# MoE expert-weight ring: new arena layout for the slot buffers and an earlier load of the second group's last unit

A Trainium2 kernel in raw Bass, reviewed for correctness before it was run.

## The reference

~~~python
import jax, jax.numpy as jnp
from jax import lax
import numpy as np
D_MODEL = 2048
BATCH = 1
SEQ = 256
DEPTH = 1
DEC_BATCH = 8
DEC_SEQ = 4
PAST_LEN = 1024
PAGE_SIZE = 128
HEAD_DIM = 128
N_MIX_HEADS = D_MODEL // HEAD_DIM
MEM_HEADS = 4
FOX_HEADS = (N_MIX_HEADS - MEM_HEADS) // 2
HGRN_HEADS = N_MIX_HEADS - MEM_HEADS - FOX_HEADS
FOX_W = FOX_HEADS * HEAD_DIM
HGRN_W = HGRN_HEADS * HEAD_DIM
MEM_W = MEM_HEADS * HEAD_DIM
MIX_W = FOX_W + HGRN_W + MEM_W
IN_W = 3 * FOX_W + FOX_HEADS + 4 * HGRN_W + MEM_W
MEM_TOKENS = 256
Q_BLOCK = 128
HGRN_CHUNK = 64
N_GROUPS = 4
EXPERTS_PER_GROUP = 8
N_EXPERTS = N_GROUPS * EXPERTS_PER_GROUP
EXPERT_FF = D_MODEL // 4
TOP_K = 2
MOE_BLOCK = 128
EPS = 1e-6
FOX_FORGET_BIAS = 2.0
kernel_name = 'hymba_fox_hgrn2_hier_moe_step'
def rms_norm(x, g):
    xf = x.astype(jnp.float32)
    y = xf * lax.rsqrt(jnp.mean(xf * xf, axis=-1, keepdims=True) + EPS)
    return (y * g.astype(jnp.float32)).astype(x.dtype)
def project(xn, w_in, b_f, g_fq, g_fk, lb, g_mq):
    B, L, _ = xn.shape
    sizes = (FOX_W, FOX_W, FOX_W, FOX_HEADS, HGRN_W, HGRN_W, HGRN_W, HGRN_W)
    cuts, acc = [], 0
    for s in sizes:
        acc += s
        cuts.append(acc)
    fq, fk, fv, ff, hq, hf, hi, hg, mq = jnp.split(xn @ w_in, cuts, axis=-1)
    heads = lambda t, n: t.reshape(B, L, n, HEAD_DIM)
    fox_q = rms_norm(heads(fq, FOX_HEADS), g_fq)
    fox_k = rms_norm(heads(fk, FOX_HEADS), g_fk)
    fox_v = heads(fv, FOX_HEADS)
    fox_logf = jax.nn.log_sigmoid((ff + b_f).astype(jnp.float32))
    z = heads(hf, HGRN_HEADS).astype(jnp.float32)
    hgrn_logf = jnp.logaddexp(jnp.log(lb), jnp.log1p(-lb) + jax.nn.log_sigmoid(z))
    hgrn_k = -jnp.expm1(hgrn_logf)
    hgrn_q = jax.nn.silu(heads(hq, HGRN_HEADS)) * HEAD_DIM ** -0.5
    hgrn_v = heads(hi, HGRN_HEADS)
    mem_q = rms_norm(heads(mq, MEM_HEADS), g_mq)
    return fox_q, fox_k, fox_v, fox_logf, hgrn_q, hgrn_k, hgrn_v, hgrn_logf, hg, mem_q
def fox_attend(q, k, v, c_q, c_k, q_pos, k_pos):
    s = jnp.einsum('bqhd,bkhd->bhqk', q, k).astype(jnp.float32) * HEAD_DIM ** -0.5
    s = s + (jnp.swapaxes(c_q, 1, 2)[..., :, None] - jnp.swapaxes(c_k, 1, 2)[..., None, :])
    s = jnp.where(k_pos[None, :] <= q_pos[:, None], s, -jnp.inf)
    p = jax.nn.softmax(s, axis=-1).astype(v.dtype)
    return jnp.einsum('bhqk,bkhd->bqhd', p, v)
def fox_prompt(q, k, v, logf):
    B, S, H, Dh = q.shape
    nb = S // Q_BLOCK
    c = jnp.cumsum(logf, axis=1)
    k_pos = jnp.arange(S)
    qb = jnp.moveaxis(q.reshape(B, nb, Q_BLOCK, H, Dh), 1, 0)
    cb = jnp.moveaxis(c.reshape(B, nb, Q_BLOCK, H), 1, 0)
    def block(args):
        i, q_i, c_i = args
        q_pos = i * Q_BLOCK + jnp.arange(Q_BLOCK)
        return fox_attend(q_i, k, v, c_i, c, q_pos, k_pos)
    o = lax.map(block, (jnp.arange(nb), qb, cb))
    return jnp.moveaxis(o, 0, 1).reshape(B, S, H, Dh)
def hgrn2_chunked(q, k, v, logf, S0):
    B, L, H, Dk = q.shape
    out_dtype, st_dtype = v.dtype, S0.dtype
    q, k, v, logf = (a.astype(jnp.float32) for a in (q, k, v, logf))
    C = HGRN_CHUNK if L % HGRN_CHUNK == 0 else L
    n = L // C
    to_chunks = lambda a: jnp.moveaxis(a.reshape(B, n, C, *a.shape[2:]), 1, 0)
    tri = jnp.tril(jnp.ones((C, C), bool))[None, :, :, None, None]
    def step(S, inp):
        qc, kc, vc, gc = inp
        b = jnp.cumsum(gc, axis=1)
        o_inter = jnp.einsum('bthk,bhkv->bthv', qc * jnp.exp(b), S)
        diff = b[:, :, None] - b[:, None, :]
        decay = jnp.exp(jnp.where(tri, diff, -jnp.inf))
        A = jnp.einsum('bthk,btshk,bshk->bhts', qc, decay, kc)
        o_intra = jnp.einsum('bhts,bshv->bthv', A, vc)
        b_last = b[:, -1]
        S_new = S * jnp.exp(b_last)[..., None] + jnp.einsum(
            'bshk,bshv->bhkv', kc * jnp.exp(b_last[:, None] - b), vc)
        return S_new, o_inter + o_intra
    S_fin, o = lax.scan(step, S0.astype(jnp.float32),
                        (to_chunks(q), to_chunks(k), to_chunks(v), to_chunks(logf)))
    o = jnp.moveaxis(o, 0, 1).reshape(B, L, H, -1)
    return o.astype(out_dtype), S_fin.astype(st_dtype)
def memory_kv(mem, g_mem, w_mkv, g_mk):
    B, M, _ = mem.shape
    mk, mv = jnp.split(rms_norm(mem, g_mem) @ w_mkv, 2, axis=-1)
    mk = rms_norm(mk.reshape(B, M, MEM_HEADS, HEAD_DIM), g_mk)
    return mk, mv.reshape(B, M, MEM_HEADS, HEAD_DIM)
def memory_attend(q, mk, mv):
    s = jnp.einsum('bqhd,bmhd->bhqm', q, mk).astype(jnp.float32) * HEAD_DIM ** -0.5
    p = jax.nn.softmax(s, axis=-1).astype(mv.dtype)
    return jnp.einsum('bhqm,bmhd->bqhd', p, mv)
def merge_heads(fox_o, hgrn_o, hg, mem_o, g_hn, w_out):
    B, L = fox_o.shape[:2]
    hgrn_o = rms_norm(hgrn_o, g_hn).reshape(B, L, HGRN_W) * jax.nn.silu(hg)
    cat = jnp.concatenate([fox_o.reshape(B, L, FOX_W), hgrn_o, mem_o.reshape(B, L, MEM_W)], axis=-1)
    return cat @ w_out
def expert_dispatch(x, expert, gate, w_gate, w_up, w_down):
    T, D = x.shape
    A = T * TOP_K
    n_blocks = -(-(A + N_EXPERTS * (MOE_BLOCK - 1)) // MOE_BLOCK)
    cap = n_blocks * MOE_BLOCK
    flat_e = expert.reshape(A)
    flat_t = jnp.repeat(jnp.arange(T, dtype=jnp.int32), TOP_K)
    flat_g = gate.reshape(A)
    order = jnp.argsort(flat_e)
    e_sorted = flat_e[order]
    counts = jnp.zeros((N_EXPERTS,), jnp.int32).at[flat_e].add(1)
    padded = (counts + MOE_BLOCK - 1) // MOE_BLOCK * MOE_BLOCK
    pad_start = jnp.cumsum(padded) - padded
    start = jnp.cumsum(counts) - counts
    dest = pad_start[e_sorted] + jnp.arange(A, dtype=jnp.int32) - start[e_sorted]
    slot_tok = jnp.full((cap,), T, jnp.int32).at[dest].set(flat_t[order])
    slot_gate = jnp.zeros((cap,), jnp.float32).at[dest].set(flat_g[order])
    block_first = jnp.arange(n_blocks, dtype=jnp.int32) * MOE_BLOCK
    block_e = jnp.minimum(jnp.searchsorted(jnp.cumsum(padded), block_first, side='right'), N_EXPERTS - 1)
    x_pad = jnp.concatenate([x, jnp.zeros((1, D), x.dtype)], axis=0)
    def run(args):
        e, tok = args
        xb = x_pad[tok]
        return (jax.nn.silu(xb @ w_gate[e]) * (xb @ w_up[e])) @ w_down[e]
    y = lax.map(run, (block_e, slot_tok.reshape(n_blocks, MOE_BLOCK))).reshape(cap, D)
    y = y * slot_gate[:, None].astype(y.dtype)
    return jnp.zeros((T + 1, D), y.dtype).at[slot_tok].add(y)[:T]
def hier_moe(xn, w_rg, b_rg, w_re, b_re, w_gate, w_up, w_down):
    B, L, D = xn.shape
    T = B * L
    x = xn.reshape(T, D)
    g_logits = (x @ w_rg + b_rg).astype(jnp.float32)
    g_sel = jnp.argmax(g_logits, axis=-1)
    g_prob = jnp.take_along_axis(jax.nn.softmax(g_logits, axis=-1), g_sel[:, None], axis=1)
    e_logits = (x @ w_re + b_re).astype(jnp.float32).reshape(T, N_GROUPS, EXPERTS_PER_GROUP)
    e_in = jnp.take_along_axis(e_logits, g_sel[:, None, None], axis=1)[:, 0]
    top_v, top_i = lax.top_k(e_in, TOP_K)
    gate = g_prob * jax.nn.softmax(top_v, axis=-1)
    expert = (g_sel[:, None] * EXPERTS_PER_GROUP + top_i).astype(jnp.int32)
    return expert_dispatch(x, expert, gate, w_gate, w_up, w_down).reshape(B, L, D)
def setup_inputs(seed: int = 0) -> dict:
    key = jax.random.key(seed)
    ks = iter(jax.random.split(key, 40))
    nrm = lambda shape, scale=1.0: jax.random.normal(next(ks), shape, jnp.float32) * scale
    gain = lambda shape: 1.0 + 0.02 * nrm(shape)
    n_pages = PAST_LEN // PAGE_SIZE
    n_used = DEC_BATCH * n_pages
    n_pool = n_used + max(1, n_used // 4)
    page_table = jax.random.permutation(next(ks), n_pool)[:n_used].reshape(DEC_BATCH, n_pages).astype(jnp.int32)
    return {
        'x_prompt': nrm((BATCH, SEQ, D_MODEL)),
        'x_sample': nrm((DEC_BATCH, DEC_SEQ, D_MODEL)),
        'cache_fox_k': nrm((DEPTH, n_pool, PAGE_SIZE, FOX_HEADS, HEAD_DIM)),
        'cache_fox_v': nrm((DEPTH, n_pool, PAGE_SIZE, FOX_HEADS, HEAD_DIM)),
        'cache_fox_logf': jax.nn.log_sigmoid(FOX_FORGET_BIAS + nrm((DEPTH, n_pool, PAGE_SIZE, FOX_HEADS))),
        'cache_mem_k': nrm((DEPTH, DEC_BATCH, MEM_TOKENS, MEM_HEADS, HEAD_DIM)),
        'cache_mem_v': nrm((DEPTH, DEC_BATCH, MEM_TOKENS, MEM_HEADS, HEAD_DIM)),
        'state_hgrn': nrm((DEPTH, DEC_BATCH, HGRN_HEADS, HEAD_DIM, HEAD_DIM), 0.5),
        'page_table': page_table,
        'mem_prompt': nrm((BATCH, MEM_TOKENS, D_MODEL)),
        'g_attn_norm': gain((DEPTH, D_MODEL)),
        'w_in': nrm((DEPTH, D_MODEL, IN_W), D_MODEL ** -0.5),
        'b_fox_f': FOX_FORGET_BIAS + 0.1 * nrm((DEPTH, FOX_HEADS)),
        'g_fox_q': gain((DEPTH, HEAD_DIM)),
        'g_fox_k': gain((DEPTH, HEAD_DIM)),
        'lb_logits': nrm((DEPTH + 1, HGRN_W), 0.1),
        'g_hgrn_out': gain((DEPTH, HEAD_DIM)),
        'g_mem_norm': gain((DEPTH, D_MODEL)),
        'w_mem_kv': nrm((DEPTH, D_MODEL, 2 * MEM_W), D_MODEL ** -0.5),
        'g_mem_q': gain((DEPTH, HEAD_DIM)),
        'g_mem_k': gain((DEPTH, HEAD_DIM)),
        'w_out': nrm((DEPTH, MIX_W, D_MODEL), MIX_W ** -0.5),
        'g_ffn_norm': gain((DEPTH, D_MODEL)),
        'w_router_group': nrm((DEPTH, D_MODEL, N_GROUPS), D_MODEL ** -0.5),
        'b_router_group': nrm((DEPTH, N_GROUPS), 0.01),
        'w_router_expert': nrm((DEPTH, D_MODEL, N_EXPERTS), D_MODEL ** -0.5),
        'b_router_expert': nrm((DEPTH, N_EXPERTS), 0.01),
        'w_gate_e': nrm((DEPTH, N_EXPERTS, D_MODEL, EXPERT_FF), D_MODEL ** -0.5),
        'w_up_e': nrm((DEPTH, N_EXPERTS, D_MODEL, EXPERT_FF), D_MODEL ** -0.5),
        'w_down_e': nrm((DEPTH, N_EXPERTS, EXPERT_FF, D_MODEL), EXPERT_FF ** -0.5),
    }
def reference(x_prompt, x_sample, cache_fox_k, cache_fox_v, cache_fox_logf, cache_mem_k, cache_mem_v,
              state_hgrn, page_table, mem_prompt, g_attn_norm, w_in, b_fox_f, g_fox_q, g_fox_k,
              lb_logits, g_hgrn_out, g_mem_norm, w_mem_kv, g_mem_q, g_mem_k, w_out, g_ffn_norm,
              w_router_group, b_router_group, w_router_expert, b_router_expert,
              w_gate_e, w_up_e, w_down_e):
    Bp = x_prompt.shape[0]
    Bd, L = x_sample.shape[:2]
    P = page_table.shape[1] * cache_fox_k.shape[2]
    lbs = jnp.cumsum(jax.nn.softmax(lb_logits.astype(jnp.float32), axis=0), axis=0)
    hp, hs = x_prompt, x_sample
    fkp, fvp, flp, hsp, mkp, mvp, fks, fvs, fls, hss = ([] for _ in range(10))
    for l in range(DEPTH):
        lb = lbs[l].reshape(HGRN_HEADS, HEAD_DIM)
        fq, fk, fv, flf, hq, hk, hv, hlf, hg, mq = project(
            rms_norm(hp, g_attn_norm[l]), w_in[l], b_fox_f[l], g_fox_q[l], g_fox_k[l], lb, g_mem_q[l])
        fox_o = fox_prompt(fq, fk, fv, flf)
        S0 = jnp.zeros((Bp, HGRN_HEADS, HEAD_DIM, HEAD_DIM), jnp.float32)
        hgrn_o, S_p = hgrn2_chunked(hq, hk, hv, hlf, S0)
        mk, mv = memory_kv(mem_prompt, g_mem_norm[l], w_mem_kv[l], g_mem_k[l])
        mem_o = memory_attend(mq, mk, mv)
        hp = hp + merge_heads(fox_o, hgrn_o, hg, mem_o, g_hgrn_out[l], w_out[l])
        hp = hp + hier_moe(rms_norm(hp, g_ffn_norm[l]), w_router_group[l], b_router_group[l],
                           w_router_expert[l], b_router_expert[l], w_gate_e[l], w_up_e[l], w_down_e[l])
        fkp.append(fk); fvp.append(fv); flp.append(flf); hsp.append(S_p); mkp.append(mk); mvp.append(mv)
        fq, fk, fv, flf, hq, hk, hv, hlf, hg, mq = project(
            rms_norm(hs, g_attn_norm[l]), w_in[l], b_fox_f[l], g_fox_q[l], g_fox_k[l], lb, g_mem_q[l])
        k_all = jnp.concatenate([cache_fox_k[l][page_table].reshape(Bd, P, FOX_HEADS, HEAD_DIM), fk], axis=1)
        v_all = jnp.concatenate([cache_fox_v[l][page_table].reshape(Bd, P, FOX_HEADS, HEAD_DIM), fv], axis=1)
        lf_past = cache_fox_logf[l][page_table].reshape(Bd, P, FOX_HEADS).astype(jnp.float32)
        c_all = jnp.cumsum(jnp.concatenate([lf_past, flf], axis=1), axis=1)
        c_all = c_all - c_all[:, -1:]
        fox_o = fox_attend(fq, k_all, v_all, c_all[:, P:], c_all, P + jnp.arange(L), jnp.arange(P + L))
        hgrn_o, S_s = hgrn2_chunked(hq, hk, hv, hlf, state_hgrn[l])
        mem_o = memory_attend(mq, cache_mem_k[l], cache_mem_v[l])
        hs = hs + merge_heads(fox_o, hgrn_o, hg, mem_o, g_hgrn_out[l], w_out[l])
        hs = hs + hier_moe(rms_norm(hs, g_ffn_norm[l]), w_router_group[l], b_router_group[l],
                           w_router_expert[l], b_router_expert[l], w_gate_e[l], w_up_e[l], w_down_e[l])
        fks.append(fk); fvs.append(fv); fls.append(flf); hss.append(S_s)
    return (hp, hs,
            jnp.stack(fkp), jnp.stack(fvp), jnp.stack(flp), jnp.stack(hsp), jnp.stack(mkp), jnp.stack(mvp),
            jnp.stack(fks), jnp.stack(fvs), jnp.stack(fls), jnp.stack(hss))
_drawn_inputs = setup_inputs
def setup_inputs(seed=0):
    import zlib
    import numpy as np
    out = dict(_drawn_inputs(seed))
    spreads = {}
    factors = {'g_fox_q': 14.61,
     'g_fox_k': 8.123,
     'g_hgrn_out': 11.51,
     'g_mem_norm': 2.795,
     'g_mem_q': 8.0,
     'g_mem_k': 2.946,
     'b_router_group': 28.227,
     'b_router_expert': 18.03,
     'g_ffn_norm': 3.879,
     'cache_fox_logf': 2.779}
    for name, (base, spread) in spreads.items():
        noise = np.random.default_rng([zlib.crc32(name.encode()), seed]).standard_normal(out[name].shape)
        drawn = base * np.exp(spread * noise) if base else spread * noise
        out[name] = __import__('jax').numpy.asarray(drawn.astype(out[name].dtype))
    for name, factor in factors.items():
        out[name] = (out[name] * factor).astype(out[name].dtype)
    return out
~~~

## The kernel before

This version passed the check below.

Parts that the change does not touch are left out, as marked.

~~~python
from contextlib import ExitStack
import concourse.bass as bass
from concourse import mybir
D = 2048
P = 128
KC = D // P
SEQ = 256
NB, NL = 8, 4
NS = NB * NL
T = SEQ + NS
TILES = [(0, P), (P, P), (SEQ, NS)]
MEM = 256
HF, HG, HM = 6, 6, 4
FW, MW = HF * P, HM * P
IN_W = 7 * FW + HF + MW
FF_COL = 3 * FW
NPG, PG = 8, 128
POOL = 80
PAST = NPG * PG
KEYS = PAST + NS
CH = 16
NCH = SEQ // CH
NE, NG, EPG = 32, 4, 8
FFW = 512
FB = FFW // P
EPS = 1e-6
SCALE = float(P) ** -0.5
NEG = -1.0e30
HQ, HFG, HI, HGT, FQ, FK, FV, MQ = 0, 6, 12, 18, 24, 30, 36, 42
NBLK = 46
NN = HF + HF + HM + HM + HG
SLOTS = 32
XQ = P // SLOTS
QUADS = NE // XQ
GROUPS = 6
FRONT = 4480
GPQ = GROUPS - 1
RING = 7
RING_DONE = [128 * QUADS] * 3 + [0] * 3
def build(nc, x_prompt, x_sample, cache_fox_k, cache_fox_v, cache_fox_logf, cache_mem_k, cache_mem_v,
# ... lines 41 to 46 left out
    ALU, ACT, AX = mybir.AluOpType, mybir.ActivationFunctionType, mybir.AxisListType
# ... lines 48 to 52 left out
    w_out_d = w_out[0].rearrange("(k p) n -> p k n", p=P)
    w_gate_r = w_gate_e[0].rearrange("e (q p k) n -> e q p k n", q=2, p=P)
    w_up_r = w_up_e[0].rearrange("e (q p k) n -> e q p k n", q=2, p=P)
    w_down_r = w_down_e[0].rearrange("e (q p k) n -> e q p k n", q=2, p=P)
# ... lines 57 to 65 left out
    with ctx:
        ctx.enter_context(nc.allow_non_contiguous_dma(reason="small vectors and column blocks"))
        def sb(name, shape, dt=f32):
            return ctx.enter_context(nc.sbuf_tensor(name, shape, dt))
        def sem(name):
            return ctx.enter_context(nc.semaphore(name))
# ... lines 72 to 91 left out
        G_ATT, G_MEM, G_FFN = cols[:, 0:KC], cols[:, KC:2 * KC], cols[:, 2 * KC:3 * KC]
# ... lines 93 to 106 left out
        RAW = 0
        CAT = RAW + NBLK * T
        MRAW = CAT + KC * T
        MTOK = MRAW + 8 * MEM
        TOK = MTOK + 2 * 1024
        WORK = TOK + 9 * FW
# ... lines 113 to 125 left out
        WEND = WORK + KC * T + 2 * KC * 384 + KC * HF
# ... lines 127 to 129 left out
            return view(TOK + n * 2 * T, 2, T)
        gQ, gF, gV, gO, gKT, gTmp = (heads2(n) for n in range(6))
        gW = [heads2(6), heads2(7)]
        gQW = [heads2(8), heads2(9)]
        gS = view(TOK + 10 * 2 * T, 160)
        decays = sb("decays", [P, HG, NCH + NB])
        front = sb("front", [P, FRONT])
        front_at = [0]
        def in_front(rows, *dims):
            n = 1
            for d in dims:
                n *= d
            a = front[0:rows, front_at[0]:front_at[0] + n]
            front_at[0] += n
            assert front_at[0] <= FRONT
            if len(dims) == 2:
                return a.rearrange("p (a b) -> p a b", b=dims[1])
            if len(dims) == 3:
                return a.rearrange("p (a b c) -> p a b c", b=dims[1], c=dims[2])
            return a
        vpar = view(TOK, 2, 2, FW)
        vsam = view(TOK + 4 * FW, FW)[0:NS]
        states = view(TOK + 5 * FW, NCH, P)
        vmask = [view(TOK + 5 * FW + NCH * P + n * 4 * P, 4, P) for n in range(2)]
        ff_strips = view(TOK + 5 * FW + NCH * P, T)
        s_in = [view(MTOK + n * NB * P, NB, P) for n in range(2)]
        ktil = in_front(P, 3, P)
        parity = sb("parity", [P, 2])
        strip_sum = sb("strip_sum", [P, 32])
        probs = view(RAW, 2, SEQ)
        probsT = view(RAW + 2 * SEQ, 2, 2, P)
        kpage = [view(TOK + (6 + g) * FW, FW) for g in range(3)] + [view(RAW + 1024 + g * FW, FW) for g in range(5)]
        vpage = [[view(WORK + (4 + g) * FW, FW) for g in range(NPG)],
                 [view(MTOK + 5 * MEM + g * FW, FW) for g in range(6)] + [view(RAW + FV * T + g * FW, FW) for g in range(2)]]
        keysT = view(WORK + 12 * FW, HF, PAST)
        dprob = view(WORK + 12 * FW + HF * PAST, 256 + NS)
        same_row = view(WORK + 12 * FW + HF * PAST + 256 + NS, P)
        mk_in = view(MRAW, 2, MW)
        mv_in = view(MRAW + 2 * MW, 2, MW)
        mkeysT = view(MRAW + 4 * MW, HM, MEM)
        mprob = view(MRAW + 4 * MW + HM * MEM, MEM)
        dprobT = view(4864, 5, P)
        dout = view(4864 + 5 * P, FW + P)
        wo_slot = [view(o, KC, 256) for o in (RAW, WORK, WORK + 4096)]
        attnT = view(WORK + 9216, 2, T)
        h_tok = view(TOK, 3, D)
        UNIT = 4096
        LATE, LATE_END = 5 * UNIT, TOK
        HSC = TOK + 3 * D
        YT = HSC + 3 * D
        UNIT5 = YT + KC * T
        FREE = UNIT5 + UNIT
        UNIT_AT = (UNIT, 2 * UNIT, UNIT5, 0, 3 * UNIT, 4 * UNIT)
        whole = [view(o, UNIT) for o in UNIT_AT] + [front[:, 0:UNIT]]
        YB = (0, 1, 6, 7)
        def group_unit(g, x):
            if x < 2:
                return whole[(0, 1, 4)[(2 * g + x) % 3]]
            return whole[((2, 5), (3, 6))[x - 2][g % 2]]
        h_scaled = view(HSC, 3, D)
        def in_halves(a):
            return a.rearrange("t (q p k) -> t q k p", q=2, p=P)
        def by_half(a):
            return a.rearrange("t (q k p) -> t q k p", q=2, p=P)
        xgT = view(YT, KC, P)
        yslot = view(YT + KC * P, D)
        hT = view(FREE, FB, P)
        hS = view(FREE + FB * P, FFW)
        pick_tok = view(FREE + 2 * FB * P, 3, XQ, SLOTS)
        pick_gate = view(FREE + 2 * FB * P + 3 * P, 3, XQ, SLOTS)
        w_rt = view(FREE, KC, NG + NE)
        xgain = view(FREE + KC * (NG + NE), 2, T)
        gate_slot = view(FREE + 2 * FB * P + 6 * P, T)
        g_ffn_r = sb("g_ffn_r", [P, KC])
        def late(*dims):
            nonlocal LATE
            n = 1
            for d in dims:
                n *= d
            LATE += n
            assert LATE <= LATE_END
            return view(LATE - n, *dims)
        logits = late(3, NG + NE)
        b_rt = late(NG + NE)[0:1]
        rw = late(3, 2 * NE)
        gates = late(3, NE)
        choice = late(3, 2, NE)
        c1g = late(3, NE)
        slot_of = late(3, NE)
        iota1 = late(SLOTS)
        over = late(3, NE)
        chosen = over
        n_over = late(2)
        lgT = xgain[0:NG + NE, 0, :]
        ssq_part = late(3, KC)
        sq_out = late(P)
        b_all = late(NG + NE)
        overflow = sb("overflow", [P, 1], i32)
        g_xnT = view(YT, KC, T)
        g_hT = view(HSC, FB, T)
        gbc = view(HSC + FB * T, T)
        gcol = view(FREE, 3, P)
        g_hS = view(FREE + 3 * P, 2, T)
        wg_u = [whole[n].rearrange("p (k n) -> p k n", k=KC) for n in (0, 2)]
        wu_u = [whole[n].rearrange("p (k n) -> p k n", k=KC) for n in (1, 3)]
        wd_u = [whole[n].rearrange("p (k n) -> p k n", k=FB) for n in (4, 5)]
        PARTS = [(t, c) for t in range(3) for c in range(4)]
        LAST_PARTS = [(t, c) for c in range(4) for t in range(3)]
        GPARTS = [(u, t, c) for u in range(2) for t in range(3) for c in range(2)]
        NPART = len(PARTS)
        assert NPART == len(GPARTS)
        HTF = [(t, c, 4) for t in range(2) for c in range(0, KC, 4)] + [(2, 0, KC)]
        HT_FILLS = len(HTF)
        def ht_out(f):
            t, c, m = HTF[f]
            return PS[:, 4 * (f % 2), :].rearrange("p (c t) -> p c t", c=m)[:, :, 0:TILES[t][1]]
        q_fox = sb("q_fox", [P, HF * 36])
        q_mem = sb("q_mem", [P, HM, 32])
        part_max = sb("part_max", [P, 1])
        row_min = sb("row_min", [1, P])
        inv = sb("inv", [P, 2])
        mix = sb("mix", [P, HF + HM, NL])
# ... lines 252 to 270 left out
        PS = ctx.enter_context(nc.psum_tensor("PS", [P, 8, 512], f32))
# ... lines 272 to 321 left out
        ht_drained = sem("ht_drained")
        lg_filled = sem("lg_filled")
        bias_filled = sem("bias_filled")
        lgT_set = bias_filled
# ... lines 326 to 328 left out
        unit_in = [sem(f"unit_in{n}") for n in range(6)]
        group_in = unit_in[0:3]
        moe_prep = sem("moe_prep")
        rank_filled = sem("rank_filled")
# ... lines 333 to 417 left out
        NORM = [(mem_tok_in[:, 0], P, 3), (mem_tok_in[:, 1], P, 4),
                (x_tok[:, 0], P, 0), (x_tok[:, 1], P, 1), (x_tok[:, 2], NS, 2)]
        FILLS = [(n, c, 4) for n in range(4) for c in range(0, KC, 4)] + [(4, 0, KC)]
# ... lines 421 to 423 left out
        NORMS = [(raw[:, FQ + h, :], T, 0) for h in range(HF)] + [(raw[:, FK + h, :], T, 1) for h in range(2)] + \
                [(mraw[:, h, :], MEM, 3) for h in range(HM)] + [(raw[:, FK + h, :], T, 1) for h in range(2, HF)]
        NA = len(NORMS)
        NORMS += [(cat[:, 6 + h, :], T, 4) for h in range(HG)]
        NB0 = len(NORMS)
        NORMS += [(raw[:, MQ + h, :], T, 2) for h in range(HM)]
        assert NN == len(NORMS) and NA == 16
        SUMS = [range(4 * q, 4 * q + 4) for q in range(4)] + [range(NA, NA + 4), range(NA + 4, NA + 6), range(NB0, NN)]
        SLOT = [n % 8 for n in range(NA)] + [0, 1, 2, 3, 4, 5] + [6, 7, 0, 1]
        STRIP = [n % 4 for n in range(NA)] + [0, 1, 2, 3, 0, 1] + [0, 1, 2, 3]
        ROW = [n // 4 for n in range(NA)] + [0, 0, 0, 0, 1, 1] + [2, 2, 2, 2]
        SPREAD = [range(4 * q, 4 * q + 4) for q in range(4)] + [range(n, n + 2) for n in (NB0, NB0 + 2, NA, NA + 2, NA + 4)]
# ... lines 436 to 440 left out
        TOKF = memory_fills(4) + memory_fills(0) + by_token_fills(ktok, FK)[0:2] + by_token_fills(vtok, FV) + by_token_fills(ktok, FK)[2:6]
        NTF = len(TOKF)
        TOKB = [6, 7] * 6 + [7] * 4
        KU = 14
# ... lines 445 to 453 left out
        UNITS = [(True, h, qb) for h in range(HF) for qb in range(2)] + \
                [(False, h, qb) for h in range(HM) for qb in range(2)]
        NU = len(UNITS)
# ... lines 457 to 459 left out
        ORDER = [3, 4, 5, 0, 1, 2]
        LAST = [FK + h for h in range(HF)] + [FV + h for h in range(HF)] + [MQ + h for h in range(HM)] + [HGT + h for h in range(HG)]
        NLAST = len(LAST)
        LAST0 = 8 + 4 * 6
        NFILL = LAST0 + NLAST
        STEP_AT = [(12, 14)] + [(n, k) for n in range(13, 18) for k in (4, 11)] + \
# ... lines 466 to 469 left out
        def _(sp):
# ... lines 471 to 526 left out
            sp.wait_ge(ptrow_in, 16)
            def load_key_page(b, g, first=False):
                page = sp.value_load(ptab_row[0:1, ds(b * NPG + g, 1)], min_val=0, max_val=POOL - 1)
                if not first:
                    sp.wait_ge(kt_filled, b * KU + (3 * (g // 2) + 3 - KU))
                sp.dma_start(kpage[g], k_pages[ds(page, 1)].rearrange("g t n -> t (g n)")).then_inc(k_in[g], 16)
            def load_mem_keys(b, first=False):
                if not first:
                    sp.wait_ge(kt_filled, b * KU)
                sp.dma_start(mk_in, cache_mem_k[0][ds(b, 1)].rearrange("b (a t) h d -> t (b a) (h d)", t=P)).then_inc(mk_loaded, 16)
# ... lines 537 to 553 left out
            for n in (1, 2):
                sp.dma_start(wo_slot[n], w_out_d[:, :, n * 256:(n + 1) * 256]).then_inc(wo_in[n], 16)
            assert no == N_ROWS_OUT
            sp.wait_ge(out_done, 16 * no)
            for t, (t0, n) in enumerate(TILES):
                sp.dma_start(h_tok[0:n, t, :], x_tok_d[t]).then_inc(x_again, 16)
            sp.dma_start(b_rt[:, 0:NG], b_router_group).then_inc(rt_in, 16)
            sp.dma_start(b_rt[:, NG:NG + NE], b_router_expert).then_inc(rt_in, 16)
            sp.dma_start(w_rt[:, :, 0:NG], w_rg_d).then_inc(rt_in, 16)
            sp.dma_start(w_rt[:, :, NG:NG + NE], w_re_d).then_inc(rt_in, 16)
            for n in range(3, 8):
                sp.wait_ge(wo_filled, 2 * (n - 2))
                sp.dma_start(wo_slot[n % 3], w_out_d[:, :, n * 256:(n + 1) * 256]).then_inc(wo_in[n % 3], 16)
            def load_unit(p, g, x):
                src = (w_gate_r, w_up_r, w_down_r)[g // 2]
                sp.dma_start(group_unit(g, x).rearrange("p (k n) -> p k n", n=src.shape[4]),
                             src[ds(p * XQ + x, 1), g % 2].rearrange("e p k n -> p (e k) n")).then_inc(group_in[g % 3], 16)
            def load_last_unit(x):
                sp.dma_start(group_unit(GROUPS - 1, x)[:, 0:D], w_down_q[(QUADS - 1) * XQ + x, 2]).then_inc(group_in[2], 16)
            def load_last_columns():
                for c in range(4):
                    cols = slice(c * 512, (c + 1) * 512)
                    for x in range(XQ):
                        sp.dma_start(group_unit(GROUPS - 1, x)[:, D + c * 512:D + (c + 1) * 512],
                                     w_down_q[(QUADS - 1) * XQ + x, 3, :, cols]).then_inc(last_in[c], 16)
            def ring_loads(p, last=False):
                for g in range(GROUPS):
                    for x in (0, 2, 3, 1):
                        if x == 1:
                            if g == 0:
                                sp.wait_ge(yst_filled, p * 4)
                            else:
                                sp.wait_ge(units_used, p * GPQ + g)
                        if last and g == GROUPS - 1:
                            load_last_unit(x)
                        else:
                            load_unit(p, g, x)
                if last:
                    load_last_columns()
            def load_first(g, x):
                sp.dma_start(group_unit(g, x).rearrange("p (k n) -> p k n", n=FFW), w_gate_r[x, g]).then_inc(group_in[g % 3], 16)
            for x in range(3):
                load_first(0, x)
            load_first(1, 3)
            sp.wait_ge(wo_filled, 14)
            load_first(0, 3)
            sp.wait_ge(h_added, 3 * KC)
            for x in (0, 2):
                load_first(1, x)
            sp.wait_ge(units_used, 1)
            load_unit(0, 1, 1)
            for g in range(2, GROUPS):
                for x in (0, 2, 3, 1):
                    if x == 1:
                        sp.wait_ge(units_used, g)
                    load_unit(0, g, x)
            with sp.Fori(0, QUADS - 2) as i:
                ring_loads(i + 1)
            ring_loads(QUADS - 1, True)
            def expert_loads(e, first=False):
                for c in range(2):
                    cols = slice(c * 256, (c + 1) * 256)
                    if not first:
                        sp.wait_ge(mg_filled, e * 4 + (2 * c - 2))
                    for q in range(2):
                        sp.dma_start(wg_u[c][:, 8 * q:8 * q + 8, :],
                                     w_gate_r[ds(e, 1), q, :, :, cols].rearrange("e p k n -> p (e k) n")).then_inc(unit_in[2 * c], 16)
                    if not first:
                        sp.wait_ge(mu_filled, e * 4 + (2 * c - 2))
                    for q in range(2):
                        sp.dma_start(wu_u[c][:, 8 * q:8 * q + 8, :],
                                     w_up_r[ds(e, 1), q, :, :, cols].rearrange("e p k n -> p (e k) n")).then_inc(unit_in[2 * c + 1], 16)
                for c in range(2):
                    cols = slice(c * 1024, (c + 1) * 1024)
                    if not first:
                        sp.wait_ge(md_filled, e * NPART + (6 * c - 5))
                    sp.dma_start(wd_u[c], w_down_d[ds(e, 1), :, :, cols].rearrange("e p k n -> p (e k) n")).then_inc(unit_in[4 + c], 16)
            sp.wait_ge(overflow_set, 1)
            n_past = sp.value_load(overflow[0:1, 0:1], min_val=0, max_val=2 * T)
            with sp.If(n_past > 0):
                sp.wait_ge(ht_filled, KC + HT_FILLS)
                expert_loads(0, True)
                with sp.Fori(0, NE - 1) as e:
                    expert_loads(e + 1)
                sp.wait_ge(part_added, (QUADS + NE) * NPART)
            for n, (t, c) in enumerate(LAST_PARTS):
                w = TILES[t][1]
                sp.wait_ge(part_added, (QUADS - 1) * NPART + n + 1)
                sp.dma_start(y_tok_d[t][:, c * 512:(c + 1) * 512], h_tok[0:w, t, c * 512:(c + 1) * 512]).then_inc(h_out, 16)
            sp.wait_ge(h_out, 16 * NPART)
        @block.gpsimd
        def _(pool):
            n_set = 0
            def fill(ap, v):
                nonlocal n_set
                pool.memset(ap, v).then_inc(consts_set, 1)
                n_set += 1
            def pick(ap, op, value, base, pattern, cm):
                nonlocal n_set
                pool.wait_ge(consts_set, n_set)
# ... lines 654 to 741 left out
        def _(act):
# ... lines 743 to 980 left out
            def pair_act(p, last=False):
# ... lines 982 to 985 left out
                act.wait_ge(g_filled, p + 1)
                act.activation(gate_slot[:, :], PS[:, 7, 0:T], ACT.Copy).then_inc(g_copied, 1)
                for n in range(4) if last else (0, 2):
                    act.wait_ge(yst_filled, p * 4 + (n + 1))
# ... lines 990 to 995 left out
            with act.If(n_past > 0):
                with act.Fori(0, NE) as e:
                    act.wait_ge(g_filled, e + (QUADS + 1))
                    act.activation(gbc[:, :], PS[:, 6, 0:T], ACT.Copy).then_inc(g_copied, 1)
                    for j in range(FB):
                        act.wait_ge(mg_filled, e * 4 + (j + 1))
                        act.wait_ge(hs_done, e * 4 + (j + 1))
                        act.activation(g_hS[:, j % 2, :], PS[:, j % 2, 0:T], ACT.Silu).then_inc(pair_silu, 1)
        @block.vector
        def _(dve):
# ... lines 1006 to 1071 left out
            S_OFF = [0, 64, 112, 144]
# ... lines 1073 to 1299 left out
            def block_gain(n):
                dve.wait_ge(ht_filled, n + 1)
                if n >= 2:
                    dve.wait_ge(lg_filled, n - 1)
                dve.tensor_scalar(xgain[:, n % 2, :], PS[:, 5 + n % 2, 0:T], G_FFN[:, n:n + 1], None, ALU.mult).then_inc(ht_drained, 1)
            dve.wait_ge(d_ot, NB)
# ... lines 1306 to 1319 left out
            block_gain(KC - 1)
            dve.wait_ge(lg_filled, KC)
            dve.tensor_copy(lgT, PS[0:NG + NE, 4, 0:T]).then_inc(lgT_set, 1)
            dve.wait_ge(h_ssq, 3 * KC)
# ... lines 1324 to 1326 left out
            dve.wait_ge(h_rstd, 3)
            dve.wait_ge(lg_filled, KC + 1)
            for t, (t0, w) in enumerate(TILES):
                ins = dve.scalar_tensor_tensor(out=logits[0:w, t, :], in0=PS[0:w, 7, 64 + t * 64:64 + t * 64 + NG + NE],
# ... lines 1331 to 1334 left out
            def bc(a, n):
                return a.to_broadcast([P, 3, n])
            first = rw[:, :, 40:48]
            for n in range(EPG):
                ins = dve.memset(first[:, :, n:n + 1], float(EPG - n))
            step(ins)
            def one_hot(out, x, m, tmp):
                n = x.shape[2]
                step(dve.tensor_reduce(m, x, AX.X, ALU.max))
                step(dve.tensor_tensor(out, x, bc(m, n), ALU.is_equal))
                step(dve.tensor_tensor(out, out, first[:, :, 0:n], ALU.mult))
                step(dve.tensor_reduce(tmp, out, AX.X, ALU.max))
                step(dve.tensor_tensor(out, out, bc(tmp, n), ALU.is_equal))
# ... lines 1348 to 1369 left out
            dve.wait_ge(rank_filled, 1)
            dve.tensor_copy(iota1, PS[:, 5, 128:128 + SLOTS])
            for t, (t0, w) in enumerate(TILES):
                ins = dve.tensor_tensor(slot_of[0:w, t, :], chosen[0:w, t, :], PS[0:w, 5, t * NE:(t + 1) * NE], ALU.mult)
# ... lines 1374 to 1388 left out
            def pick_pair(p):
                for t in range(3):
                    ins = dve.tensor_tensor(pick_tok[:, t, :, :], iota1.rearrange("p (a s) -> p a s", a=1).to_broadcast([P, XQ, SLOTS]),
                                            slot_of[:, t, ds(p * XQ, XQ)].rearrange("p (x a) -> p x a", a=1).to_broadcast([P, XQ, SLOTS]),
                                            ALU.is_equal)
                ins.then_inc(picked_set, 1)
            def gathered_out(p, parts=range(4)):
                for c in parts:
                    dve.wait_ge(xg_filled, p * 4 + (c + 1))
                    dve.tensor_tensor(xgT[:, 4 * c:4 * c + 4, :], PS[:, 2 + c, :].rearrange("p (c s) -> p c s", s=P),
                                      g_ffn_r[:, 4 * c:4 * c + 4].rearrange("p (c a) -> p c a", a=1).to_broadcast([P, 4, P]),
                                      ALU.mult).then_inc(xg_drained, 1)
            def pair_dve(p, first=False, last=False):
                if not first:
                    dve.wait_ge(g_filled, p)
                dve.wait_ge(picked_set, p + 1)
                for t in range(3):
                    ins = dve.tensor_tensor(pick_gate[:, t, :, :], pick_tok[:, t, :, :],
                                            gates[:, t, ds(p * XQ, XQ)].rearrange("p (x a) -> p x a", a=1).to_broadcast([P, XQ, SLOTS]), ALU.mult)
                ins.then_inc(pg_set, 1)
                if not last:
# ... lines 1410 to 1425 left out
            gate_values()
            step(dve.tensor_scalar(over, slot_of, float(SLOTS), None, ALU.is_gt))
            step(dve.tensor_reduce(n_over[:, 0:1], over.rearrange("p t e -> p (t e)"), AX.X, ALU.add))
            dve.tensor_tensor(over, over, gates, ALU.mult).then_inc(slots_set, 1)
# ... lines 1430 to 1432 left out
            gathered_out(0, range(1, 4))
            pair_dve(0, first=True)
            with dve.Fori(0, QUADS - 2) as i:
                pair_dve(i + 1)
# ... lines 1437 to 1439 left out
            with dve.If(n_past > 0):
# ... lines 1441 to 1450 left out
                with dve.Fori(0, NE) as e:
                    dve.wait_ge(g_filled, e + QUADS)
                    dve.tensor_copy(gcol[:, :, :], over[:, :, ds(e, 1)].to_broadcast([P, 3, P])).then_inc(gcol_set, 1)
                    dve.wait_ge(g_copied, e + (QUADS + 1))
                    for j in range(FB):
                        dve.wait_ge(mu_filled, e * 4 + (j + 1))
                        dve.wait_ge(pair_silu, e * 4 + (QUADS + j + 1))
# ... lines 1458 to 1467 left out
        def _(pe):
# ... lines 1469 to 1481 left out
            for f in range(8):
                tokens_transposed(f)
            def project(bank, w, rhs, wt, c, m=P, between=None):
                for k in range(KC):
                    last = pe.matmul(PS[0:m, bank, 0:w], wt[:, k, c:c + m], rhs[:, k, :], start=(k == 0), stop=(k == KC - 1))
                    if between is not None and k < KC - 1:
                        between(k)
                last.then_inc(blk_filled, 1)
# ... lines 1490 to 1518 left out
            with pe.Fori(0, 3) as g:
                for half in (1, 0):
                    pe.wait_ge(w_in_slot[half], g * 32 + (96 - 16 * half))
                    for n in range(3):
                        b = ORDER.index(3 * half + n)
                        pe.wait_ge(blk_drained, g * 6 + (8 + b + 1))
                        def between(k, b=b):
                            at = ({7: 0, 10: 1, 13: 2} if b == 1 else {3: 0, 7: 1, 11: 2, 13: 3}).get(k)
                            if b and at is not None and (at < 3 or b >= 4):
                                intra(g, 3 * (b - 1) + max(b - 4, 0) + at)
                        project(3 * half + n, T, xT, wslot[half], n * P, between=between)
# ... lines 1530 to 1604 left out
            SPREAD_DONE = [4, 8, 12, 16, 18, 20, 22, 24, 26]
# ... lines 1606 to 1679 left out
            def states_between(n, k):
                if n == 0 and 2 <= k < 14 and k % 2 == 0:
                    if k == 2:
                        pe.wait_ge(hg_done, 4)
                    values_by_token(k // 2 - 1)
                h = n - 1
                if k == 2 and 0 <= h < HG:
                    keys_by_token(h)
                if k == 6:
# ... lines 1689 to 1692 left out
                if 0 <= h < HG:
                    if k == 8:
                        inter_sample(h)
                    if k == 9:
                        sample_parts(h, 0)
                if 0 < h <= HG and k == 1:
                    sample_parts(h - 1, 1)
            def norms_between(n, k):
# ... lines 1701 to 1721 left out
            def units_between(n, k):
                at = (n, k)
                if n == 12 and 2 <= k <= 12 and k % 2 == 0:
                    tokens_out(6 + (k - 2) // 2)
                if n in (13, 14) and k in (1, 8):
                    tokens_out(12 + 2 * (n - 13) + k // 8)
                if at in ((13, 13), (14, 13), (16, 7)):
# ... lines 1729 to 1815 left out
            def decode_values(b):
# ... lines 1817 to 1821 left out
                for a in range(2):
                    for n, (c, w) in enumerate(((0, 512), (512, 256))):
                        for j in range(4):
                            pe.matmul(PS[strip(j), 6 + n, 0:w], dprobT[:, a, strip(j)], vpage[b % 2][2 * j + a][:, c:c + w],
                                      start=(a == 0), stop=(a == 1 and j // 2 != n))
                for j, (n, c, w) in enumerate(((0, 0, 256), (0, 256, 256), (1, 512, 128), (1, 640, 128))):
                    pe.matmul(PS[strip(j), 6 + n, c - 512 * n:c - 512 * n + w], dprobT[0:NS, 2, strip(0)], vtok[0:NS, 2, c:c + w],
# ... lines 1829 to 1872 left out
            def block_logits(n):
                pe.wait_ge(ht_drained, n + 1)
                last = pe.matmul(PS[0:NG + NE, 4, 0:T], w_rt[:, n, :], xgain[:, n % 2, :], start=(n == 0), stop=(n == KC - 1))
                last.then_inc(lg_filled, 1)
            pe.wait_ge(d_out, NB)
            for n in range(KC + 3):
# ... lines 1879 to 1893 left out
                if n >= 3:
                    block_logits(n - 3)
            pe.wait_ge(lgT_set, 2)
            for t, (t0, w) in enumerate(TILES):
                last = pe.transpose(PS[0:w, 7, 64 + t * 64:64 + t * 64 + NG + NE], lgT[:, t0:t0 + w], ident[0:NG + NE, 0:NG + NE])
            last.then_inc(lg_filled, 1)
            pe.wait_ge(moe_prep, 2)
            pe.matmul(PS[:, 5, 128:128 + SLOTS], ones[:, :], tri_le[:, 0:SLOTS], start=True, stop=True)
            for t, (t0, w) in enumerate(TILES):
                o = PS[0:w, 5, t * NE:(t + 1) * NE]
                for a in range(t):
                    pe.matmul(o, ones[:, 0:w], chosen[:, a, :], start=(a == 0), stop=False)
                last = pe.matmul(o, tri_le[0:w, 0:w], chosen[0:w, t, :], start=(t == 0), stop=True)
            last.then_inc(rank_filled, 1)
            def gather(p, chunks):
                for c in chunks:
                    o = PS[:, 2 + c // 4, (c % 4) * P:(c % 4 + 1) * P]
                    for t in range(3):
                        last = pe.matmul(o, h_scaled[:, t, c * P:(c + 1) * P], pick_tok[:, t, :, :].rearrange("p x s -> p (x s)"),
                                         start=(t == 0), stop=(t == 2))
                    if c % 4 == 3:
                        last.then_inc(xg_filled, 1)
            def scatter(p, parts, last_pair=False):
                for n in parts:
                    t, c = (LAST_PARTS if last_pair else PARTS)[n]
                    if last_pair:
                        if t == 0:
                            pe.wait_ge(yst_act, p * 2 + (c + 1))
                    elif t == 0:
                        pe.wait_ge((yst_act, yst_dve)[c % 2], p * 2 + (c // 2 + 1))
                    if n >= 4:
                        pe.wait_ge(part_added, p * NPART + (n - 3))
                    t0, w = TILES[t]
                    pe.matmul(PS[0:w, 2 + n % 4, :], gate_slot[:, t0:t0 + w], yslot[:, c * 512:(c + 1) * 512],
                              start=True, stop=True).then_inc(part_filled, 1)
            def pair_pe(p, first=False, last_pair=False):
                if not first:
                    pe.wait_ge(xg_drained, p * 4 + 4)
                for which in range(2):
                    for q in range(2):
                        g = 2 * which + q
                        if first and g == 1:
                            gather(0, range(8, KC))
                        pe.wait_ge(group_in[g % 3], p * 128 + (64 * (g // 3) + 64))
                        for k in range(8):
                            kk = 8 * q + k
                            if first and which == 0 and k % 4 == 0:
                                pe.wait_ge(xg_drained, kk // 4 + 1)
                            for x in range(XQ):
                                wt = group_unit(g, x).rearrange("p (k n) -> p k n", n=FFW)
                                last = pe.matmul(PS[x * SLOTS:(x + 1) * SLOTS, which, :], xgT[:, kk, x * SLOTS:(x + 1) * SLOTS], wt[:, k, :],
                                                 start=(kk == 0), stop=(kk == KC - 1))
                        last.then_inc(units_used, 1)
                        if g == 0 and not first:
                            scatter(p - 1, range(NPART // 2, NPART))
                        if g == 2 and not last_pair:
                            pe.wait_ge(picked_set, p + 2)
                            if not first:
                                pe.wait_ge(part_added, p * NPART)
                            gather(p + 1, range(8))
                pe.wait_ge(pg_set, p + 1)
                for t, (t0, w) in enumerate(TILES):
                    last = pe.matmul(PS[:, 7, t0:t0 + w], pick_gate[0:w, t, :, :].rearrange("p x s -> p (x s)"), ident[0:w, 0:w],
                                     start=True, stop=True)
                last.then_inc(g_filled, 1)
                if not last_pair:
                    gather(p + 1, range(8, 12))
                pe.wait_ge(pair_h, p + 1)
                if first:
                    pe.wait_ge(overflow_set, 1)
                for k in range(FB):
                    if last_pair and k >= 2:
                        src = hS[:, k * P:(k + 1) * P]
                    else:
                        src = hS[:, :].rearrange("p (q f k) -> p q k f", q=2, k=2)[:, k // 2, k % 2, :]
                    last = pe.transpose(PS[:, 6, k * P:(k + 1) * P], src, ident[:, :])
                last.then_inc(ph_filled, 1)
                if not last_pair:
                    gather(p + 1, range(12, KC))
                pe.wait_ge(pair_hT, p + 1)
                pe.wait_ge(g_copied, p + 1)
                for q in range(FB - 1 if last_pair else FB):
                    g = 4 + q // 2
                    if q % 2 == 0:
                        pe.wait_ge(group_in[g % 3], p * 128 + 128)
                    for n in range(4):
                        for x in range(XQ):
                            wt = group_unit(g, x)[:, (q % 2) * D:(q % 2 + 1) * D]
                            last = pe.matmul(PS[x * SLOTS:(x + 1) * SLOTS, YB[n], :], hT[:, q, x * SLOTS:(x + 1) * SLOTS],
                                             wt[:, n * 512:(n + 1) * 512], start=(q == 0), stop=(q == FB - 1))
                        if q == FB - 1:
                            last.then_inc(yst_filled, 1)
                        elif q == 1 and n == 3:
                            last.then_inc(units_used, 1)
                if last_pair:
                    for n in range(4):
                        pe.wait_ge(last_in[n], LAST_IN0[n] + 64)
                        for x in range(XQ):
                            wt = group_unit(GROUPS - 1, x)[:, D:2 * D]
                            last = pe.matmul(PS[x * SLOTS:(x + 1) * SLOTS, YB[n], :], hT[:, FB - 1, x * SLOTS:(x + 1) * SLOTS],
                                             wt[:, n * 512:(n + 1) * 512], start=False, stop=True)
                        last.then_inc(yst_filled, 1)
                        if n:
# ... lines 1997 to 2012 left out
            with pe.If(n_past > 0):
# ... lines 2014 to 2021 left out
                with pe.Fori(0, NE) as e:
# ... lines 2023 to 2025 left out
                    last.then_inc(g_filled, 1)
                    for j in range(FB):
                        for which, wt, sem_filled in ((0, wg_u, mg_filled), (1, wu_u, mu_filled)):
                            if j % 2 == 0:
                                pe.wait_ge(unit_in[j + which], e * 32 + (RING_DONE[j + which] + 32))
# ... lines 2031 to 2034 left out
                            for k in range(KC):
                                last = pe.matmul(PS[:, 2 * which + j % 2, 0:T], wt[j // 2][:, k, (j % 2) * P:(j % 2 + 1) * P],
                                                 g_xnT[:, k, :], start=(k == 0), stop=(k == KC - 1))
                            last.then_inc(sem_filled, 1)
                    pe.wait_ge(pair_hT, e * 4 + (QUADS + 4))
                    for n, (u, t, c) in enumerate(GPARTS):
# ... lines 2041 to 2043 left out
                        t0, w = TILES[t]
                        for k in range(FB):
                            last = pe.matmul(PS[0:w, 4 + n % 2, :], g_hT[:, k, t0:t0 + w], wd_u[u][:, k, c * 512:(c + 1) * 512],
                                             start=(k == 0), stop=(k == FB - 1))
                        last.then_inc(md_filled, 1)
N_CONSTS = 29
G_STEPS = 42
N_ROWS_OUT = 8
_INS = ['x_prompt', 'x_sample', 'cache_fox_k', 'cache_fox_v', 'cache_fox_logf', 'cache_mem_k', 'cache_mem_v',
# ... lines 2053 to 2055 left out
_OUTS = [(1, 256, 2048), (8, 4, 2048), (1, 1, 256, 6, 128), (1, 1, 256, 6, 128), (1, 1, 256, 6), (1, 1, 6, 128, 128),
         (1, 1, 256, 4, 128), (1, 1, 256, 4, 128), (1, 8, 4, 6, 128), (1, 8, 4, 6, 128), (1, 8, 4, 6), (1, 8, 6, 128, 128)]
def kernel(**inputs):
# ... lines 2059 to 2064 left out
    for name in _INS:
        a = _np.ascontiguousarray(inputs[name])
        arrays[f"in_{name}_dram"] = a
        args.append(nc.dram_tensor(f"in_{name}_dram", a.shape, _mybir.dt.from_np(a.dtype), kind="ExternalInput").ap())
    for i, shape in enumerate(_OUTS):
        args.append(nc.dram_tensor(f"out_{i}_dram", shape, _mybir.dt.float32, kind="ExternalOutput").ap())
# ... lines 2071 to 2074 left out
~~~

## The change

The first expert pair used to wait for its first gate group to be consumed before the last unit of the second gate group could be loaded, because that unit shared a ring buffer with the first group. The change rearranges the arena so that the still idle slot buffers (`yslot`, `hT`, `hS`, `gate_slot`) form one contiguous run of `UNIT` columns, called `ahead`. The unit for `(g, x) == (1, 1)` is loaded there as soon as the router logits are finished, and the first pair reads it from there. `UNIT5` moves below `YT`, and the pick matrices move above `ahead`, to make the run contiguous.

~~~diff
--- before.py
+++ after.py
@@ -175,11 +175,12 @@
         h_tok = view(TOK, 3, D)
         UNIT = 4096
         LATE, LATE_END = 5 * UNIT, TOK
         HSC = TOK + 3 * D
-        YT = HSC + 3 * D
-        UNIT5 = YT + KC * T
-        FREE = UNIT5 + UNIT
+        UNIT5 = HSC + 3 * D
+        YT = UNIT5 + UNIT
+        FREE = YT + KC * T
+        PICKS = YT + KC * P + UNIT
         UNIT_AT = (UNIT, 2 * UNIT, UNIT5, 0, 3 * UNIT, 4 * UNIT)
         whole = [view(o, UNIT) for o in UNIT_AT] + [front[:, 0:UNIT]]
         YB = (0, 1, 6, 7)
         def group_unit(g, x):
@@ -194,13 +195,14 @@
         xgT = view(YT, KC, P)
         yslot = view(YT + KC * P, D)
         hT = view(FREE, FB, P)
         hS = view(FREE + FB * P, FFW)
-        pick_tok = view(FREE + 2 * FB * P, 3, XQ, SLOTS)
-        pick_gate = view(FREE + 2 * FB * P + 3 * P, 3, XQ, SLOTS)
+        pick_tok = view(PICKS, 3, XQ, SLOTS)
+        pick_gate = view(PICKS + 3 * P, 3, XQ, SLOTS)
+        ahead = view(YT + KC * P, UNIT)
         w_rt = view(FREE, KC, NG + NE)
         xgain = view(FREE + KC * (NG + NE), 2, T)
-        gate_slot = view(FREE + 2 * FB * P + 6 * P, T)
+        gate_slot = view(FREE + 2 * FB * P, T)
         g_ffn_r = sb("g_ffn_r", [P, KC])
         def late(*dims):
             nonlocal LATE
             n = 1
@@ -599,10 +601,11 @@
             load_first(0, 3)
             sp.wait_ge(h_added, 3 * KC)
             for x in (0, 2):
                 load_first(1, x)
+            sp.wait_ge(lg_filled, KC + 1)
+            sp.dma_start(ahead.rearrange("p (k n) -> p k n", n=FFW), w_gate_r[1, 1]).then_inc(group_in[1], 16)
             sp.wait_ge(units_used, 1)
-            load_unit(0, 1, 1)
             for g in range(2, GROUPS):
                 for x in (0, 2, 3, 1):
                     if x == 1:
                         sp.wait_ge(units_used, g)
@@ -1939,9 +1942,10 @@
                             kk = 8 * q + k
                             if first and which == 0 and k % 4 == 0:
                                 pe.wait_ge(xg_drained, kk // 4 + 1)
                             for x in range(XQ):
-                                wt = group_unit(g, x).rearrange("p (k n) -> p k n", n=FFW)
+                                wt = ahead if first and (g, x) == (1, 1) else group_unit(g, x)
+                                wt = wt.rearrange("p (k n) -> p k n", n=FFW)
                                 last = pe.matmul(PS[x * SLOTS:(x + 1) * SLOTS, which, :], xgT[:, kk, x * SLOTS:(x + 1) * SLOTS], wt[:, k, :],
                                                  start=(kk == 0), stop=(kk == KC - 1))
                         last.then_inc(units_used, 1)
                         if g == 0 and not first:
~~~

## The check

The check is the build for the chip, then a run in the instruction-level simulator with its race detector on. The run must end, and the outputs must be finite and agree with the reference within bounds. The ways it can end:

A. it passes
B. a data race: two accesses to the same memory (SBUF, PSUM or DRAM) that nothing orders, a PSUM bank conflict among them
C. a semaphore race: a wait that different increments can meet, or an increment or clear that is not ordered with a wait and can change what the wait sees
D. deadlock or hang: instructions wait on each other for ever, whether the build finds the cycle, the simulator stops, or the run times out
E. NaN or inf turns up in an output or on the way
F. wrong values: finite, but they differ from the reference by more than the check allows
G. a read of memory that was never written or still holds another tile's data, or an access out of bounds
H. the build refuses the kernel: no space, an operand or instruction that the hardware rules do not allow, or a check of the builder such as low-precision accumulation
I. the chip stops the program with an error

## The review, before the run

**Layout in arena columns.** `MRAW` = 17856, `MTOK` = 19904, `TOK` = 21952, `WORK` = 28864, `HSC` = 28096.

| Buffer | Before | After |
|---|---|---|
| `UNIT5` | 38848..42944 | 34240..38336 |
| `YT` | 34240..38848 | 38336..42944 |
| `FREE` | starts at 42944 | unchanged |
| `ahead` | none | 40384..44480 |
| `pick_tok`, `pick_gate` | 43968..44736 | 44480..45248 |

`WEND` is 45856, so everything fits.

**`ahead` against the router buffers.** It covers `w_rt` (42944..43520) and `xgain` with `lgT` (43520..44096). PE reads these last in the `lgT` transposes, whose final one raises `lg_filled` to `KC + 1`. SP waits for exactly that value. Safe.

**`ahead` against its later owners.** It also covers `yslot`, `hT`, `hS` and `gate_slot`. The visible `gate_slot` write waits on `g_filled`, which PE raises after group 3, so the group 1 reads are finished. `hT` and `yslot` depend on still later PE work. The write of `hS` is not shown, but its data need the finished gate sum. `pick_tok` is written earlier, and it starts exactly where `ahead` ends. Safe.

**Counts.** `group_in[1]` still receives 4 × 16 = 64 for group 1. Removing `load_unit(0, 1, 1)` and adding the `ahead` load balance. The next load into `whole[0]` is (3, 0), issued after `units_used` reached 2. Safe.

**Deadlock.** The logits need `w_rt`, `h_tok` and the out-projection weights, all issued by SP before the new wait. Safe.

**Overflow path.** `g_xnT` now ends at 42944 and `whole[2]` at 38336, so they are disjoint. `gcol` and `g_hS` keep their places. Safe.

**The moved `UNIT5`, the least trustworthy place.** `whole[2]` is `group_unit(0, 2)`. It is filled by `for x in range(3): load_first(0, x)`, which stands before `sp.wait_ge(wo_filled, 14)`. So the question is what lives at 34240..38336 while the out-projection is running.

- `wo_slot[2]` is `view(WORK + 4096, KC, 256)`, which is 32960..37056. It overlaps the new `UNIT5` in 34240..37056, or 2816 columns.
- `attnT` is `view(WORK + 9216, 2, T)`, which is 38080..38656. It overlaps in 38080..38336.
- The old `UNIT5` began at 38848, clear of both, so the load needed no wait.

Next, what SP knows when it issues that load. The loop `for n in range(3, 8)` waits for `wo_filled >= 2 * (n - 2)`, so its last wait is 10. Each column block adds 2, so blocks 0 to 4 are done. Block 5 sits in `wo_slot[2]` (5 % 3 = 2) and is complete only at 12.

PE may therefore still be reading block 5 while the DMA writes gate weights over it. The DMA that brings block 5 in may itself be in flight, because SP waits on no `wo_in[2]` before the unit load. The Trainium skill's page "DMA: Bandwidth & Descriptors" says that sharing a queue does not order two DMAs. The later `wo_filled >= 14` comes after this load and cannot protect it.

The `attnT` overlap is worse placed. By its name and shape it stages projection blocks, so it would stay live through the last block; its uses are in omitted lines. `h_added >= 3 * KC` is also waited on only later.

In time, blocks 6 and 7 and two units are queued ahead of this transfer, so block 5 may happen to survive. A race detector needs only the absent order. The fault is an unordered access; wrong sums would be a consequence. The load would need to move behind `h_added`, or `UNIT5` would need to stay above `attnT`.

**Dtypes and shapes.** `ahead` has 4096 columns, rearranged to 8 × 512 like every gate unit. Fine.

Chances: A 3, B 91, C 1, D 1, E 0.5, F 2, G 0.5, H 0.5, I 0.5.

Forecast: B

## The result

The version failed with a data race.

~~~text
RaceCondition: Single-core race (core 0)
WRITE(arena) without proper synchronization with prior op READ(arena) which is PE instruction #2939, but this WRITE is only synchronized with PE instructions through #2926. The current op is SDMA packets on HWDGE queue of SP (qSPDynamicHW) engines 0,1,2,3,4,5,6,7,8,9,10,11,12,13,14,15 (#143 on engine 0).
Prior Instruction I-7843 :  PE Matmult out=[dt.float32@PS_set:[[4096, 128], [1, 288]]] in=[dt.float32@arena_set+14688:[[45888, 128], [1, 288]], dt.float32@arena_set+34240:[[45888, 128], [1, 128]]] start_tensor_calc=False stop_tensor_calc=False tile_size=(128, 128) tile_position=(0, 0) 
Current Instruction I-481 :  SP DMACopy out=[dt.float32@arena_set+34240:[[45888, 128], [1, 4096]]] in=[dt.float32@in_w_gate_e_dram_set+2097152:[[4096, 128], [1, 4096]]] queue=qSPDynamicHW mode=Copy oob_is_err=True cce_op=AluOpType.bypass single_packet=False ant_dge_precooked=True  update:S[unit_in0]+=16
~~~

## The repair

A later version passed the same check. Against the failing version:

~~~diff
--- before.py
+++ after.py
@@ -165,19 +165,19 @@
         dprob = view(WORK + 12 * FW + HF * PAST, 256 + NS)
         same_row = view(WORK + 12 * FW + HF * PAST + 256 + NS, P)
         mk_in = view(MRAW, 2, MW)
         mv_in = view(MRAW + 2 * MW, 2, MW)
         mkeysT = view(MRAW + 4 * MW, HM, MEM)
         mprob = view(MRAW + 4 * MW + HM * MEM, MEM)
         dprobT = view(4864, 5, P)
         dout = view(4864 + 5 * P, FW + P)
         wo_slot = [view(o, KC, 256) for o in (RAW, WORK, WORK + 4096)]
-        attnT = view(WORK + 9216, 2, T)
+        attnT = view(WORK + 16384, 2, T)
         h_tok = view(TOK, 3, D)
         UNIT = 4096
         LATE, LATE_END = 5 * UNIT, TOK
         HSC = TOK + 3 * D
         UNIT5 = HSC + 3 * D
         YT = UNIT5 + UNIT
         FREE = YT + KC * T
         PICKS = YT + KC * P + UNIT
         UNIT_AT = (UNIT, 2 * UNIT, UNIT5, 0, 3 * UNIT, 4 * UNIT)
@@ -588,21 +588,23 @@
                                 sp.wait_ge(units_used, p * GPQ + g)
                         if last and g == GROUPS - 1:
                             load_last_unit(x)
                         else:
                             load_unit(p, g, x)
                 if last:
                     load_last_columns()
             def load_first(g, x):
                 sp.dma_start(group_unit(g, x).rearrange("p (k n) -> p k n", n=FFW), w_gate_r[x, g]).then_inc(group_in[g % 3], 16)
-            for x in range(3):
+            for x in range(2):
                 load_first(0, x)
             load_first(1, 3)
+            sp.wait_ge(wo_filled, 12)
+            load_first(0, 2)
             sp.wait_ge(wo_filled, 14)
             load_first(0, 3)
             sp.wait_ge(h_added, 3 * KC)
             for x in (0, 2):
                 load_first(1, x)
             sp.wait_ge(lg_filled, KC + 1)
             sp.dma_start(ahead.rearrange("p (k n) -> p k n", n=FFW), w_gate_r[1, 1]).then_inc(group_in[1], 16)
             sp.wait_ge(units_used, 1)
             for g in range(2, GROUPS):
~~~

## Which parts matter

Each of these was run through the same check:

- only the part of the repair at lines 174 to 174 (from `attnT = view(WORK + 9216, 2, T)`) of the failing version: failed with a data race, as before
- only the part of the repair at lines 597 to 600 (from `for x in range(3):`) of the failing version: failed with a data race, as before

## Why

The fault lies in the pair `UNIT5 = HSC + 3 * D` and the unchanged `for x in range(3): load_first(0, x)`. `group_unit(0, 2)` is `whole[2]`, which is the view at `UNIT5`. The change moved it from columns 38848..42944 to 34240..38336 of the arena. The load that fills it stayed where it was.

At the old address the load needed no protection from the out-projection. At the new one it meets two live buffers:

- `wo_slot[2]`, at `WORK + 4096`, covers 32960..37056. The overlap is 34240..37056.
- `attnT`, at `WORK + 9216`, covers 38080..38656. The overlap is 38080..38336.

The message names the first one. The write is to `arena_set+34240`, 4096 columns, from element 2097152 of the gate weights. That is 2 × 2048 × 512, so it is expert 2, first half: `load_first(0, 2)`.

The PE read is 128 columns at 34240. Counted from 32960 this is 1280 = 5 × 256, so it is chunk k = 5, first half, of a block in `wo_slot[2]`. The other operand agrees: `CAT` is 13248 and 14688 − 13248 = 5 × 288, chunk 5 of `cat`. Chunk 5 is also the first chunk that touches `UNIT5`.

The block is number 5. `wo_slot[n % 3]` gives slot 2 to blocks 2 and 5 only. SP's last wait before the load is for n = 7 in `sp.wait_ge(wo_filled, 2 * (n - 2))`, which is 10. With two counts per block, as the reuse waits imply, blocks 0 to 4 are done and block 5 is not. That fits "only synchronized with PE instructions through #2926" with the read at #2939. `sp.wait_ge(wo_filled, 14)` follows the load and cannot order it.

The repair has two parts and the check needs both.

- `range(2)`, `sp.wait_ge(wo_filled, 12)` and the moved `load_first(0, 2)` put the load after block 5's last matmul. Those matmuls consumed the block, so its own DMA has landed too. Block 7 sits in `wo_slot[1]`, which ends at 32960, so a count of 12 is enough for the weights. Alone, this part still failed with a data race. Blocks 6 and 7 remain to be projected, and the old `attnT` still lies under `UNIT5`.
- `attnT = view(WORK + 16384, 2, T)` moves the staging buffer to 45248..45824. It starts where `pick_gate` ends and stops before `WEND` at 45856. Alone, this part also failed; the load still had no wait for block 5.

Together the two parts cure the fault: one adds the missing order against block 5, the other makes the ranges of `attnT` and `UNIT5` disjoint. No line of the repair is unrelated. `ahead`, `PICKS` and the early load on `lg_filled` stay unchanged in the repaired version that passed, so the check does not need them changed.

The uses of `attnT` and the increments of `wo_filled` are in omitted lines, and the messages of the two partial runs are not printed. That the run with only the loads moved failed on `attnT` is inferred from the columns. Which access to `attnT` raced is not settled.

## On a chip

Yes in kind: nothing in the kernel orders the DMA against the PE reads, so gate weights could replace out-projection weights in the middle of block 5, or staged values in `attnT`, and give finite wrong sums with no error. This rests on the printed waits and the tool message, and for `attnT` on the inference above. Whether the timing on a chip would bring it about is not run.

## The review in hindsight

The review was right, and it named the load, the slot and the block in the tool's message. What decided it was to recompute the moved arena ranges and then ask what SP knows when it issues the unmoved load: "its last wait is 10. Each column block adds 2, so blocks 0 to 4 are done. Block 5 sits in `wo_slot[2]` (5 % 3 = 2) and is complete only at 12."

It also listed the `attnT` overlap as a separate one, which the runs of parts bear out: neither part of the repair sufficed alone.

Its suggested repairs differ from the one that passed. Moving the load behind `h_added`, or keeping `UNIT5` above `attnT`, was not run as a repair of this change. The repair kept the load earlier, at a count of 12, and moved `attnT` instead.

## What to carry to other kernels

When a buffer in a hand-laid arena moves, recompute its range against every view that can be live at any time from the issue of its first writer to the end of its last read, including views from an earlier phase of the kernel. A load that carried no wait because its old address was idle has to be ordered behind the compute that still uses the new address, by a new wait or an explicit drain unless the waits that its engine has already passed cover it, or the other buffer has to move, as `attnT` did here. List each overlap separately and take the semaphore count for each: here the wait that freed the weight slot did not free the staging buffer, and the check failed until both were dealt with.
